# A change to a kernel

A Trainium2 kernel in Tile. Each change is traced through the code before it is run; then its result is given, and at the end why.

## The inputs

From the reference program:

~~~python
D_MODEL = 1024
BATCH = 1
SEQ = 512
DEPTH = 2
DEC_BATCH = 8
DEC_SEQ = 4
PAST_LEN = 4096
PAGE_SIZE = 128
N_MIXERS = 2
N_GDN = (DEPTH + 1) // 2
N_SSD = DEPTH // 2
CONV_W = 4
NORM_EPS = 1e-6
GDN_HEADS = 8
GDN_DK = 128
GDN_DV = 128
GDN_QK = GDN_HEADS * GDN_DK
GDN_VW = GDN_HEADS * GDN_DV
GDN_CONV_DIM = 2 * GDN_QK + GDN_VW
GDN_IN = GDN_CONV_DIM + GDN_VW + 2 * GDN_HEADS
GDN_CHUNK = 64
SSD_EXPAND = 2
SSD_DI = SSD_EXPAND * D_MODEL
SSD_HEADDIM = 64
SSD_HEADS = SSD_DI // SSD_HEADDIM
SSD_GROUPS = 4
SSD_DSTATE = 128
SSD_CONV_DIM = SSD_DI + 2 * SSD_GROUPS * SSD_DSTATE
SSD_IN = SSD_DI + SSD_CONV_DIM + SSD_HEADS
SSD_CHUNK = 64
D_FF = ((8 * D_MODEL + 3 * 256 - 1) // (3 * 256)) * 256
kernel_name = 'hybrid_gdn_ssd_decoder_step'
F32 = jnp.float32
_drawn_inputs = setup_inputs
def setup_inputs(seed: int = 0) -> dict:
    key = jax.random.key(seed)
    ks = iter(jax.random.split(key, 40))
    def nrm(shape, scale):
        return jax.random.normal(next(ks), shape, F32) * scale
    def dt_bias_init(shape):
        dt = jnp.exp(jax.random.uniform(next(ks), shape, F32, math.log(1e-3), math.log(0.1)))
        return dt + jnp.log(-jnp.expm1(-dt))
    def a_log_init(shape):
        return jnp.log(jax.random.uniform(next(ks), shape, F32, 1.0, 16.0))
    def gain(shape):
        return 1.0 + nrm(shape, 0.02)
    return {
        'x_prompt': nrm((BATCH, SEQ, D_MODEL), 1.0),
        'x_sample': nrm((DEC_BATCH, DEC_SEQ, D_MODEL), 1.0),
        'state_gdn_S': nrm((N_GDN, DEC_BATCH, GDN_HEADS, GDN_DK, GDN_DV), 0.05),
        'state_gdn_conv': nrm((N_GDN, DEC_BATCH, CONV_W - 1, GDN_CONV_DIM), 1.0),
        'state_ssd_h': nrm((N_SSD, DEC_BATCH, SSD_HEADS, SSD_HEADDIM, SSD_DSTATE), 0.1),
        'state_ssd_conv': nrm((N_SSD, DEC_BATCH, CONV_W - 1, SSD_CONV_DIM), 1.0),
        'mix_pre_norm': gain((DEPTH, D_MODEL)),
        'mix_post_norm': gain((DEPTH, D_MODEL)),
        'ffn_pre_norm': gain((DEPTH, D_MODEL)),
        'ffn_post_norm': gain((DEPTH, D_MODEL)),
        'gdn_w_in': nrm((N_GDN, D_MODEL, GDN_IN), D_MODEL ** -0.5),
        'gdn_conv_w': nrm((N_GDN, CONV_W, GDN_CONV_DIM), CONV_W ** -0.5),
        'gdn_A_log': a_log_init((N_GDN, GDN_HEADS)),
        'gdn_dt_bias': dt_bias_init((N_GDN, GDN_HEADS)),
        'gdn_norm_w': gain((N_GDN, GDN_DV)),
        'gdn_w_out': nrm((N_GDN, GDN_VW, D_MODEL), GDN_VW ** -0.5),
        'ssd_w_in': nrm((N_SSD, D_MODEL, SSD_IN), D_MODEL ** -0.5),
        'ssd_conv_w': nrm((N_SSD, CONV_W, SSD_CONV_DIM), CONV_W ** -0.5),
        'ssd_conv_b': nrm((N_SSD, SSD_CONV_DIM), 0.02),
        'ssd_dt_bias': dt_bias_init((N_SSD, SSD_HEADS)),
        'ssd_A_log': a_log_init((N_SSD, SSD_HEADS)),
        'ssd_D': 1.0 + nrm((N_SSD, SSD_HEADS), 0.1),
        'ssd_norm_w': gain((N_SSD, SSD_DI)),
        'ssd_w_out': nrm((N_SSD, SSD_DI, D_MODEL), SSD_DI ** -0.5),
        'ffn_w_gate': nrm((DEPTH, D_MODEL, D_FF), D_MODEL ** -0.5),
        'ffn_w_up': nrm((DEPTH, D_MODEL, D_FF), D_MODEL ** -0.5),
        'ffn_w_down': nrm((DEPTH, D_FF, D_MODEL), D_FF ** -0.5),
    }
def setup_inputs(seed=0):
    import zlib
    import numpy as np
    out = dict(_drawn_inputs(seed))
    spreads = {}
    factors = {}
    for name, (base, spread) in spreads.items():
        noise = np.random.default_rng([zlib.crc32(name.encode()), seed]).standard_normal(out[name].shape)
        drawn = base * np.exp(spread * noise) if base else spread * noise
        out[name] = __import__('jax').numpy.asarray(drawn.astype(out[name].dtype))
    for name, factor in factors.items():
        out[name] = (out[name] * factor).astype(out[name].dtype)
    return out
~~~

## The kernel

This version passes the check below. Parts that the changes do not touch are left out, as marked.

~~~python
from contextlib import ExitStack
import concourse.bass as bass
from concourse import mybir
F32 = mybir.dt.float32
F32R = mybir.dt.float32r
I32 = mybir.dt.int32
AF = mybir.ActivationFunctionType
ALU = mybir.AluOpType
PSUM = bass.MemoryType.PSUM
DRAM = bass.MemoryType.DRAM
P = 128
D = 1024
KD = D // P
SEQ = 512
NB = 8
TS = 4
T = SEQ + NB * TS
H2 = T // 2
TQ = H2 // 4
# ... lines 20 to 32 left out
RAWW = 3 + SEQ + NB * 7
# ... lines 34 to 56 left out
D_GT = 2.0
D_INV = 1
D_MG = 3
D_S1 = 0.8
D_S2 = 1.2
D_X3 = 3.0
D_BT = 1.5
D_B0 = 0.0
T_G = 5
T_F = 4
T_S = 5
BIG = 1.0e30
C_ID, C_U, C_MP, C_ONE, C_UB, C_OB, C_MS = 0, 128, 256, 384, 512, 544, 576
C_OQ, C_QQ, C_I4, C_SM, C_BM, C_SEL = 608, 640, 672, 704, 736, 744
C_SQ = 752
C_N = 816
def constants():
# ... lines 74 to 85 left out
    same = j[:, None] // TS == j[None, :] // TS
# ... lines 87 to 90 left out
    for n in range(32):
        b, t = divmod(n, TS)
        e, q = divmod(b, 4)
        c[32 * q + TS * e + t, C_SQ + n] = 1.0
        c[32 * q + 2 * TS + TS * e + t, C_SQ + 32 + n] = 1.0
    for h in range(3):
        c[32 * h:32 * h + 32, C_BM:C_BM + 8] = j[:, None] // TS == np.arange(8)[None, :]
# ... lines 98 to 106 left out
def _program(nc, tc, io, es):
    V, S, G, PE = nc.vector, nc.scalar, nc.gpsimd, nc.tensor
# ... lines 109 to 174 left out
    st = State()
    st.x = [None, None]
    st.xh = [None, None]
    st.xl = [None, None]
    st.r = [None, None]
    st.ready = [False, False]
    st.turn = 0
    st.free = [False, False]
    st.stage = 0
    st.held = [[], []]
    def half(i):
        return slice(i * H2, (i + 1) * H2)
    def load_x(hf, n):
        for k in range(0, KD, n):
            dma(st.x[hf][:, k:k + n], io["xT"][:, k:k + n, half(hf)])
    for hf in range(2):
        st.x[hf] = act.tile([P, KD, H2], F32, tag="x", name="x")
# ... lines 192 to 207 left out
    def split(hi, lo, src):
        S.activation(out=hi, in_=src, func=AF.Copy)
        V.tensor_tensor(out=lo, in0=src, in1=hi.bitcast(F32), op=ALU.subtract)
# ... lines 211 to 233 left out
    def product(ps, w, ah, al, first=True, last=True, k0=0):
# ... lines 235 to 271 left out
    def emit(u, fine=False, wide=False):
# ... lines 273 to 277 left out
        ps = mmt(wide)
        ah, al = operand(hf)
        k0 = 0
        ws = pieces(srcs)
# ... lines 282 to 317 left out
        for u, ps in zip(us, banks):
# ... lines 319 to 326 left out
        S.activation(out=a, in_=src, func=AF.Copy)
        S.activation(out=h2, in_=src, func=AF.Copy)
        V.tensor_tensor(out=lo, in0=src, in1=a.bitcast(F32), op=ALU.subtract)
    def scaled_split(hi, lo, src, w):
        S.activation(out=hi, in_=src, func=AF.Copy, scale=w)
        V.scalar_tensor_tensor(out=lo, in0=src, scalar=w, in1=hi.bitcast(F32),
                               op0=ALU.mult, op1=ALU.subtract)
    def rsqrt(src, eps):
# ... lines 335 to 337 left out
        V.tensor_scalar(out=x, in0=src, scalar1=eps, scalar2=None, op0=ALU.add)
        V.tensor_scalar(out=y.bitcast(I32), in0=x.bitcast(I32), scalar1=-0.5, scalar2=float(0x5F3759DF),
                        op0=ALU.mult, op1=ALU.add)
        V.tensor_scalar(out=h, in0=x, scalar1=-0.5, scalar2=None, op0=ALU.mult)
        V.tensor_tensor(out=t, in0=y, in1=y, op=ALU.mult)
        V.tensor_tensor(out=t, in0=t, in1=x, op=ALU.mult)
        V.tensor_scalar(out=u, in0=t, scalar1=0.375, scalar2=-1.25, op0=ALU.mult, op1=ALU.add)
        V.tensor_tensor(out=u, in0=u, in1=t, op=ALU.mult)
        V.scalar_tensor_tensor(out=y, in0=u, scalar=1.875, in1=y, op0=ALU.add, op1=ALU.mult)
        V.tensor_tensor(out=t, in0=y, in1=y, op=ALU.mult)
        V.tensor_tensor(out=t, in0=t, in1=h, op=ALU.mult)
        V.scalar_tensor_tensor(out=y, in0=t, scalar=1.5, in1=y, op0=ALU.add, op1=ALU.mult)
        return y, x
    def spread(y):
        dg = sqp.tile([P, H2], F32, tag="sq", name="dg", bufs=NSQ)[0:TQ].rearrange("p (j t) -> p j t", j=4)
        V.tensor_tensor(out=dg, in0=ident[0:TQ, 0:TQ].unsqueeze(1).to_broadcast([TQ, 4, TQ]),
                        in1=y.unsqueeze(2).to_broadcast([TQ, 4, TQ]), op=ALU.mult)
        r = bank("r")[:, 0:H2]
# ... lines 356 to 358 left out
        ps = bank("ms")[0:TQ, 0:4]
# ... lines 360 to 365 left out
    xdram = dram.tile([2, P, KD, H2], F32, name="xdram")
    class Squares:
        def __init__(self, lag=1):
            self.acc = sqp.tile([P, H2], F32, tag="acc", name="acc", bufs=2)
            self.n, self.lag, self.late = 0, lag, []
        def square(self, src):
            if self.n == 0:
                S.activation(out=self.acc, in_=src, func=AF.Square)
            else:
                t = sqp.tile([P, H2], F32, tag="sq", name="sq", bufs=NSQ)
                S.activation(out=t, in_=src, func=AF.Square)
                self.add(self.lag - 1)
                self.late.append(t)
            self.n += 1
        def add(self, left):
            while len(self.late) > left:
                V.tensor_tensor(out=self.acc, in0=self.acc, in1=self.late.pop(0), op=ALU.add)
        def sum(self):
            self.add(0)
            return self.acc
    class Pre:
        def __init__(self, hf, kind, layer, free=False):
            self.hf, self.free, self.x = hf, free, st.x[hf]
            self.w = lambda k: nrm[:, kind, layer, k:k + 1]
            self.ss = Squares(2 if free else 1)
            self.xh = act.tile([P, KD, H2], F32R, tag="x", name="xh")
            self.xl = act.tile([P, KD, H2], F32R, tag="x", name="xl")
            st.xh[hf], st.xl[hf] = self.xh, self.xl
            st.r[hf], st.free[hf] = None, free
        def square(self, k):
            x = self.x[:, k, :]
            if self.free:
                scaled_split(self.xh[:, k, :], self.xl[:, k, :], x, self.w(k))
            self.ss.square(x)
        def end(self):
            if self.free:
# ... lines 402 to 407 left out
            if self.free:
                st.r[self.hf] = sqp.tile([P, H2], F32, tag="sq", name="r", bufs=NSQ)
                S.activation(out=st.r[self.hf], in_=r, func=AF.Copy)
                while st.held[self.hf]:
                    done, ps = st.held[self.hf].pop(0)
                    done(self.hf, ps)
                return
            for k in range(KD):
                t = sqp.tile([P, H2], F32, tag="sq", name="xn", bufs=NSQ)
# ... lines 417 to 419 left out
    def scaled(out, ps, hf):
        if st.free[hf]:
# ... lines 422 to 427 left out
    class Post:
# ... lines 429 to 433 left out
        def tile(self, m):
            def done(hf, ps):
                if self.ss[hf] is None:
                    self.ss[hf] = Squares()
                self.ss[hf].square(ps)
                S.activation(out=self.fw(m, hf), in_=ps, func=AF.Copy,
                             scale=nrm[:, self.kind, self.layer, m:m + 1])
                if self.ss[hf].n == KD:
                    flow.start(self.finish(hf), D_FIN[st.stage])
            return done
        def finish(self, hf):
            y = rsq(self.ss[hf].sum(), self.e, None if self.extra is None else self.extra[:, half(hf)])
# ... lines 446 to 449 left out
            for k in range(KD):
# ... lines 451 to 453 left out
                E.tensor_tensor(out=x[:, k, :], in0=x[:, k, :], in1=f, op=ALU.add)
# ... lines 455 to 467 left out
    from_dram = [io["xT"][:, :, half(0)], io["xT"][:, :, half(1)]]
    def reload_x(hf, src):
        x = act.tile([P, KD, H2], F32, tag="x", name="x")
        dma(x, src)
        st.x[hf] = x
    def carve(t, n, h):
        return [t[:, i * 5 * h:(i + 1) * 5 * h].rearrange("p (c h) -> p c h", h=h) for i in range(n)]
    def softplus(scratch, y):
        e, z, q = scratch
        S.activation(out=e, in_=y, func=AF.Abs)
        S.activation(out=e, in_=e, func=AF.Exp, scale=-1.0)
        V.tensor_scalar(out=z, in0=e, scalar1=2.0, scalar2=None, op0=ALU.add)
        V.reciprocal(out=z, in_=z)
        V.tensor_tensor(out=z, in0=z, in1=e, op=ALU.mult)
        V.tensor_tensor(out=e, in0=z, in1=z, op=ALU.mult)
        V.tensor_scalar(out=q, in0=e, scalar1=1.0 / 17, scalar2=None, op0=ALU.mult)
        for n in (15, 13, 11, 9, 7, 5, 3):
            V.scalar_tensor_tensor(out=q, in0=q, scalar=1.0 / n, in1=e, op0=ALU.add, op1=ALU.mult)
        V.tensor_scalar(out=q, in0=q, scalar1=1.0, scalar2=2.0, op0=ALU.add, op1=ALU.mult)
        V.tensor_tensor(out=q, in0=q, in1=z, op=ALU.mult)
        V.scalar_tensor_tensor(out=q, in0=y, scalar=0.0, in1=q, op0=ALU.max, op1=ALU.add)
        return q
    class Conv:
        def __init__(self, rp, key, bias):
            self.rp, self.key = rp, key
            self.w = const.tile([P, 24, 4], F32, tag="cw" + key, name="cw")
            self.b = None
            if bias:
                self.b = const.tile([P, 24], F32, tag="cb" + key, name="cb")
            self.hist = self.rp.tile([P, 24, NB, 3], F32, tag="hist", name="hist", bufs=1)
            self.cp = self.rp.tile([P, 24, 3], F32, tag="cp", name="cp", bufs=1)
            self.cs = self.hist
            self.raw, self.Y = {}, {}
        def load(self):
            dma(self.w, io[self.key + "_cw"])
            if self.b is not None:
                dma(self.b, io[self.key + "_cb"])
            dma(self.hist, io[self.key + "_hist"])
        def done(self, m, after):
            w = self.w[:, m]
            bias = 0.0 if self.b is None else self.b[:, m:m + 1]
            def f(hf, ps):
                if hf == 0:
                    R = self.rp.tile([P, RAWW], F32, tag="raw", name="raw")
                    self.raw[m] = R
                    Y = self.rp.tile([P, T], F32, tag="conv", name="conv")
                    self.Y[m] = Y
                    G.memset(R[:, 0:3], 0.0)
                    rs = R[:, 515:RAWW].rearrange("p (b t) -> p b t", t=7)
                    G.tensor_copy(out=rs[:, :, 0:3], in_=self.hist[:, m])
                    if st.free[0]:
                        scaled(R[:, 3:3 + H2], ps, 0)
                        ps = R[:, 3:3 + H2]
                    S.activation(out=Y[:, half(0)], in_=ps, func=AF.Identity, scale=w[:, 3:4], bias=bias)
                    if not st.free[0]:
                        S.activation(out=R[:, 3:3 + H2], in_=ps, func=AF.Copy)
                    return
                R = self.raw.pop(m)
                rs = R[:, 515:RAWW].rearrange("p (b t) -> p b t", t=7)
                Y = self.Y.pop(m)
                Ys = Y[:, SEQ:T].rearrange("p (b t) -> p b t", t=TS)
                sampled = ps[:, SEQ - H2:H2].rearrange("p (b t) -> p b t", t=TS)
                if st.free[1]:
                    r = st.r[1]
                    V.tensor_tensor(out=R[:, 3 + H2:515], in0=ps[:, 0:SEQ - H2], in1=r[:, 0:SEQ - H2], op=ALU.mult)
                    V.tensor_tensor(out=rs[:, :, 3:7], in0=sampled,
                                    in1=r[:, SEQ - H2:H2].rearrange("p (b t) -> p b t", t=TS), op=ALU.mult)
                    S.activation(out=Y[:, H2:SEQ], in_=R[:, 3 + H2:515], func=AF.Identity, scale=w[:, 3:4], bias=bias)
                    S.activation(out=Ys, in_=rs[:, :, 3:7], func=AF.Identity, scale=w[:, 3:4], bias=bias)
                else:
                    S.activation(out=R[:, 3 + H2:515], in_=ps[:, 0:SEQ - H2], func=AF.Copy)
                    S.activation(out=rs[:, :, 3:7], in_=sampled, func=AF.Copy)
                    S.activation(out=Y[:, half(1)], in_=ps, func=AF.Identity, scale=w[:, 3:4], bias=bias)
                G.tensor_copy(out=self.cp[:, m], in_=R[:, 512:515])
                G.tensor_copy(out=self.cs[:, m], in_=rs[:, :, 4:7])
                for j in range(3):
                    V.scalar_tensor_tensor(out=Y[:, 0:SEQ], in0=R[:, j:j + SEQ], scalar=w[:, j:j + 1],
                                           in1=Y[:, 0:SEQ], op0=ALU.mult, op1=ALU.add)
                    V.scalar_tensor_tensor(out=Ys, in0=rs[:, :, j:j + TS], scalar=w[:, j:j + 1],
                                           in1=Ys, op0=ALU.mult, op1=ALU.add)
                after(m, Y)
            return f
        def close(self, key):
            dma(io[key + "_cp"], self.cp)
            dma(io[key + "_cs"], self.cs)
    def chunk(c):
        return slice(c * P, (c + 1) * P)
    def updates(where, items):
        of = None
        for left, rows, last, src, dst, j in items:
# ... lines 558 to 568 left out
            for b in range(4):
                V.scalar_tensor_tensor(out=s0[:, b, :], in0=s0[:, b, :], scalar=last[:, 4 * j + b:4 * j + b + 1],
                                       in1=ps[:, chunk(b)], op0=ALU.mult, op1=ALU.add)
            dma(dst[:, q, :], s0)
            yield 0.22, PACE
        st.updated = True
    def gdn():
# ... lines 576 to 584 left out
        conv = Conv(raws, "g", False)
        H = 8
# ... lines 587 to 598 left out
        def load_small():
            conv.load()
# ... lines 601 to 613 left out
        Gm = one.tile([P, 5, H], F32, name="Gm")
        hd = [State() for _ in range(H)]
        pr = [State() for _ in range(NP)]
        def rows(dst, src):
# ... lines 618 to 623 left out
            for c in range(NC):
                dma(dst[:, chunk(c)], gt[8 * c:8 * c + 8, 0:P])
            dma(dst[:, SEQ:T], gt[0:8, P:P + 32])
        def ba_done(hf, ps):
            scaled(ba[:, half(hf)], ps[0:64], hf)
# ... lines 629 to 631 left out
            for c in range(NC):
                PE.matmul(b[:, 16 * c:16 * c + 16], lhsT=ba[:, chunk(c)], rhs=I4[0:64, 0:16], start=True, stop=True)
# ... lines 634 to 637 left out
            V.tensor_tensor(out=y[:, :, 0:8], in0=cb[:, :, 8:16],
                            in1=gdt.unsqueeze(1).to_broadcast([P, 5, H]), op=ALU.add)
# ... lines 640 to 642 left out
            S.activation(out=eA, in_=gA, func=AF.Exp)
# ... lines 644 to 653 left out
            V.tensor_tensor(out=Gm, in0=Gc, in1=sp[:, :, 8:16], op=ALU.add)
            rows(gd, Gc)
            flow.start(decay(0), D_DEC0)
            S.activation(out=neG, in_=Gc, func=AF.Exp)
            rows(egd, neG)
            V.tensor_scalar(out=neG, in0=neG, scalar1=-1.0, scalar2=None, op0=ALU.mult)
        def decay(p):
            for h in (2 * p, 2 * p + 1):
# ... lines 662 to 667 left out
                for c in range(NC):
                    V.scalar_tensor_tensor(out=d.E[:, c, :], in0=gr[:, chunk(c)], scalar=Gm[:, c, h:h + 1],
                                           in1=maskP, op0=ALU.subtract, op1=ALU.min)
                V.scalar_tensor_tensor(out=d.Es, in0=gr[0:32, SEQ:T], scalar=Gm[0:32, 4, h:h + 1], in1=maskS,
                                       op0=ALU.subtract, op1=ALU.min)
                yield 0.0, 1.0
            for d in hd[2 * p:2 * p + 2]:
                S.activation(out=d.E, in_=d.E, func=AF.Exp)
                S.activation(out=d.Es, in_=d.Es, func=AF.Exp)
                d.decay = True
        def k_after(m, Y):
            h = m - 8
            p, e = divmod(h, 2)
            d = hd[h]
            d.k = t544("kT")
            S.activation(out=d.k, in_=Y, func=AF.Silu)
            if e == 0:
                pr[p].ssk = sm.tile([P, 2, 5], F32, tag="ssk", name="ssk")
                G.memset(pr[p].ssk, 1.0)
                pr[p].rk2 = sm.tile([P, 2, 5], F32, tag="rk2", name="rk2")
                pr[p].Us = sm.tile([64, 32], F32, tag="Us", name="Us")
                pr[p].inv = 0
            flow.start(k_task(h), D_KT)
        def k_task(h):
# ... lines 692 to 694 left out
            for c in range(NC):
                PE.transpose(kt[:, chunk(c)], d.k[:, chunk(c)], ident)
            kk = dbank("kk")
            for c in range(NC):
                PE.matmul(kk[:, chunk(c)], lhsT=d.k[:, chunk(c)], rhs=d.k[:, chunk(c)],
# ... lines 700 to 705 left out
            for c in range(NC):
                S.activation(out=jk, in_=kt[:, chunk(c)], func=AF.Square, accum_out=ssk[:, e, c:c + 1])
# ... lines 708 to 710 left out
            V.tensor_scalar(out=r2, in0=ssk[:, e, :], scalar1=1e-6, scalar2=None, op0=ALU.add)
            V.reciprocal(out=r2, in_=r2)
            yield lambda: getattr(d, "decay", False)
            d.M = tokt("M")
            for c in range(NC):
                V.scalar_tensor_tensor(out=d.M[:, c, :], in0=kk[:, chunk(c)], scalar=r2[:, c:c + 1],
# ... lines 717 to 727 left out
            V.tensor_reduce(out=cf[0:32, 4:5], in_=d.Es.rearrange("p (b t) -> p t b", t=TS)[:, TS - 1, :],
                            axis=mybir.AxisListType.X, op=ALU.add)
# ... lines 730 to 737 left out
        def invert(p):
# ... lines 739 to 761 left out
            for step in range(3):
# ... lines 763 to 770 left out
                V.tensor_tensor(out=rhs, in0=I2, in1=ps[0:64, 0:32], op=ALU.subtract)
                for j in range(14 - 5 * step, 9 - 5 * step, -1):
# ... lines 773 to 776 left out
                    V.tensor_reduce(out=X[:, j, j + 1:16], in_=t, axis=mybir.AxisListType.X, op=ALU.add,
# ... lines 778 to 787 left out
        def merge(p):
            Dt = tok.tile([P, 2, NC, P], F32, tag="Dt", name="Dt", bufs=2)
            G.memset(Dt, 0.0)
            Y = tokt("Y").rearrange("p (e t) (c i) -> p e t c i", t=2, i=32)
            for t in range(2):
                for e in range(2):
                    for b in range(4):
                        dma(Y[32 * b:32 * b + 32, e, t],
# ... lines 796 to 803 left out
            for e, c in ec:
                for b in blk:
                    PE.matmul(ps[b, e, c], lhsT=Mm[b, e, c], rhs=Y[b, e, 1, c], start=True, stop=True)
# ... lines 807 to 810 left out
            for e, c in ec:
                for b in blk:
                    PE.matmul(ps[b, e, 0, c], lhsT=Tm[b, e, c], rhs=Y[b, e, 0, c], start=True, stop=True)
                for b in blk:
                    PE.matmul(ps[b, e, 1, c], lhsT=Y[b, e, 0, c], rhs=Tm[b, e, c], start=True, stop=True)
            V.tensor_tensor(out=Y, in0=Y, in1=ps, op=ALU.subtract)
            yield 1.0, 1.0
            for b in blk:
                G.tensor_copy(out=Dt[b, :, :, b], in_=Y[b, :, 0])
            Dm = tok.tile([P, 2, NC, 64], F32, tag="Dm", name="Dm", bufs=1)[0:64]
            G.memset(Dm[0:32, :, :, 32:64], 0.0)
            for b in blk[0:2]:
                G.tensor_copy(out=Dm[b, :, :, b], in_=Y[b, :, 1])
# ... lines 824 to 826 left out
            for e, c in ec:
                for a, b in (blk[0:2], blk[2:4]):
                    PE.matmul(pb[b, e, c], lhsT=M[e][a, c, b], rhs=Y[a, e, 1, c], start=True, stop=True)
# ... lines 830 to 832 left out
            for e, c in ec:
                for a, b in (blk[0:2], blk[2:4]):
                    PE.matmul(px[a, e, c], lhsT=B1[b, e, c], rhs=Y[b, e, 0, c], start=True, stop=True)
            for e, c in ec:
                PE.matmul(px[blk[1], e, c], lhsT=Y[blk[1], e, 0, c], rhs=B1[blk[1], e, c],
                          start=True, stop=True)
            S.activation(out=Dt[blk[0], :, :, blk[1]], in_=px[blk[0]], func=AF.Copy, scale=-1.0)
            S.activation(out=Dm[blk[1], :, :, 0:32], in_=px[blk[1]], func=AF.Copy, scale=-1.0)
            S.activation(out=Dt[blk[2], :, :, blk[3]], in_=px[blk[2]], func=AF.Copy, scale=-1.0)
# ... lines 842 to 852 left out
            S.activation(out=Dt[0:64, :, :, 64:128], in_=ps[0:64], func=AF.Copy, scale=-1.0)
            yield 0.9, 1.0
            pr[p].Dt = Dt
        def q_after(m, Y):
            h = m
            d = hd[h]
            d.q = t544("qT")
            S.activation(out=d.q, in_=Y, func=AF.Silu)
            d.gr = t544("eg")
            dma(d.gr, egd[h].partition_broadcast(P))
            d.el = late.tile([P, 12], F32, tag="el", name="el")
            G.tensor_copy(out=d.el[:, 0:4], in_=d.gr[:, P - 1:SEQ:P])
            G.tensor_copy(out=d.el[:, 4:12], in_=d.gr[:, SEQ + TS - 1:T:TS])
            flow.start(q_task(h), D_QT)
        def q_task(h):
# ... lines 868 to 872 left out
            for c in range(NC):
                PE.matmul(qk[:, chunk(c)], lhsT=d.k[:, chunk(c)], rhs=q[:, chunk(c)],
                          start=True, stop=True)
            for c in range(NC):
                V.scalar_tensor_tensor(out=d.E[:, c, :], in0=qk[:, chunk(c)], scalar=r2[:, c:c + 1],
# ... lines 878 to 881 left out
            if e == 0:
                pr[p].qs2 = sm.tile([P, H2], F32, tag="qs2", name="qs2", bufs=3)
            ps = dbank("qss")
            for hf in range(2):
                r0 = 64 * e + 32 * hf
                PE.matmul(ps[r0:r0 + 32, 0:H2], lhsT=cst[:, C_QQ:C_QQ + 32], rhs=sq[:, half(hf)],
                          start=True, stop=True)
            PE.matmul(ps[0:32, 288:320], lhsT=d.k[:, SEQ:T], rhs=q[:, SEQ:T], start=True, stop=True)
            V.tensor_copy(out=pr[p].qs2[64 * e:64 * e + 64], in_=ps[64 * e:64 * e + 64, 0:H2])
            V.scalar_tensor_tensor(out=d.Es, in0=ps[0:32, 288:320], scalar=r2[0:32, 4:5], in1=d.Es,
                                   op0=ALU.mult, op1=ALU.mult)
            V.tensor_tensor(out=q, in0=q, in1=d.gr, op=ALU.mult)
            yield 0.5, 1.5
            d.qe = True
        def v_after(m, Y):
            h = m - 16
            v = t544("vT")
            S.activation(out=v, in_=Y, func=AF.Silu)
            flow.start(v_task(h, v), D_VT)
        def v_task(h, v):
            d = hd[h]
            p, e = divmod(h, 2)
            yield lambda: hasattr(pr[p], "irk")
            irk = pr[p].irk[:, e, :]
            vt = dbank("vtok")
            for c in range(NC):
                PE.transpose(vt[:, chunk(c)], v[:, chunk(c)], ident)
# ... lines 909 to 934 left out
        def scan(h):
# ... lines 936 to 939 left out
            for c in range(NC):
# ... lines 941 to 943 left out
                else:
                    PE.matmul(ps[:, 0:P], lhsT=d.k[:, chunk(c)], rhs=St, start=True, stop=True)
                    r = sm.tile([P, P], F32, tag="r", name="r", bufs=3)
                    V.scalar_tensor_tensor(out=r, in0=ps[:, 0:P], scalar=neG[:, c, h:h + 1],
                                           in1=d.v[:, c, :], op0=ALU.mult, op1=ALU.add)
# ... lines 949 to 954 left out
                Sn = sm.tile([P, P], F32, tag="S", name="S", bufs=4)
                if c == 0:
                    V.tensor_copy(out=Sn, in_=ps[:, 2 * P:3 * P])
                else:
                    V.scalar_tensor_tensor(out=Sn, in0=St, scalar=d.el[:, c:c + 1],
                                           in1=ps[:, 2 * P:3 * P], op0=ALU.mult, op1=ALU.add)
                if c:
                    PE.matmul(ps[:, 3 * P:], lhsT=St, rhs=d.q[:, chunk(c)], start=True, stop=False)
                PE.matmul(ps[:, 3 * P:], lhsT=w, rhs=d.E[:, c, :], start=c == 0, stop=True)
                St = Sn
                S.activation(out=o[:, chunk(c)], in_=ps[:, 3 * P:], func=AF.Copy)
# ... lines 966 to 968 left out
        def sample(h):
# ... lines 970 to 981 left out
            for e2 in range(2):
                for off, src in ((0, d.k), (2 * TS, d.q)):
                    G.tensor_copy(out=kqm[:, 4 * e2:4 * e2 + 4, off + TS * e2:off + TS * e2 + TS],
                                  in_=src[:, SEQ + 16 * e2:SEQ + 16 * e2 + 16].rearrange("p (b t) -> p b t", t=TS))
# ... lines 986 to 995 left out
            r = sm.tile([64, P], F32, tag="rs", name="rs", bufs=1)
            V.scalar_tensor_tensor(out=r[re], in0=ps[0:32, 0:P], scalar=neG[0:32, 4, h:h + 1], in1=d.vs,
                                   op0=ALU.mult, op1=ALU.add)
# ... lines 999 to 1002 left out
            w = sm.tile([32, P], F32, tag="ws", name="ws", bufs=1)
# ... lines 1004 to 1012 left out
        def o_norm(p):
            ds = hd[2 * p:2 * p + 2]
            ps = bank("oss")
            for e, d in enumerate(ds):
# ... lines 1017 to 1019 left out
                for hf in range(2):
                    r0 = 64 * e + 32 * hf
                    PE.matmul(ps[r0:r0 + 32, 0:H2], lhsT=cst[:, C_OQ:C_OQ + 32], rhs=sq[:, half(hf)],
                              start=True, stop=True)
            a = sqp.tile([P, H2], F32, tag="sq", name="oar", bufs=NSQ)
            V.tensor_tensor(out=a, in0=ps[:, 0:H2], in1=pr[p].qs2, op=ALU.add)
# ... lines 1026 to 1041 left out
            for e, d in enumerate(ds):
# ... lines 1043 to 1047 left out
                else:
                    for hf in range(2):
                        rb = spread(y.rearrange("p (j g) -> p g j", g=4)[:, 2 * e + hf])
                        o = d.o[:, half(hf)]
# ... lines 1052 to 1056 left out
        def z_done(h):
            def f(hf, ps):
                z = og[h // 4][:, h % 4, :]
                if st.free[hf]:
                    scaled(z[:, half(hf)], ps, hf)
                    ps = z[:, half(hf)]
                S.activation(out=z[:, half(hf)], in_=ps, func=AF.Silu)
# ... lines 1064 to 1150 left out
    def ffn(layer, last, before, lx, items, kept=None):
# ... lines 1152 to 1154 left out
        gt = [[[g1.tile([P, NL, H2], F32R, name=f"ga{i}{j}")] for j in range(2)] for i in range(2)]
# ... lines 1156 to 1158 left out
        def gate_done(m):
            def f(hf, ps):
                t = ev.tile([P, H2], F32, tag="sg", name="sg", bufs=3)
                V.tensor_tensor(out=t, in0=ps, in1=st.r[hf], op=ALU.mult)
                S.activation(out=t, in_=t, func=AF.Silu)
# ... lines 1164 to 1166 left out
        def up_done(m):
            def f(hf, ps):
                t = sg.pop((m, hf))
# ... lines 1170 to 1183 left out
        for i, u in enumerate(us):
            flow.until(lambda: st.ready[u[1]])
            if before is not None and (u[1] if kept is None else i == 4 * NL):
# ... lines 1187 to 1189 left out
                for i in range(2):
                    for j in range(2):
                        gt[i][j].append(g2.tile([P, KFF - NL, H2], F32R, name=f"gb{i}{j}"))
# ... lines 1193 to 1195 left out
        fw = [act.tile([P, KD, H2], F32, tag="x", name="fw") for _ in range(2)]
        post = Post(3, layer, lambda m, hf: fw[hf][:, m, :])
        class Next(Pre if not last else State):
            def square(self, k):
                if not last:
                    return super().square(k)
                dma(io["yT"][:, k, half(self.hf)], st.x[self.hf][:, k, :])
# ... lines 1203 to 1224 left out
    def ssd():
# ... lines 1226 to 1238 left out
        conv = Conv(raws, "s", True)
        conv.load()
        H = 32
# ... lines 1242 to 1256 left out
        Ac = cone.tile([P, 5, H], F32, name="Ac")
        Gm = cone.tile([P, 5, H], F32, name="sGm")
        coef = cone.tile([P, 5, H], F32, name="coef")
        el = cone.tile([P, NC, H], F32, name="sel")
        def rows(dst, src):
# ... lines 1262 to 1267 left out
            for c in range(NC):
                dma(dst[:, chunk(c)], at[32 * c:32 * c + 32, 0:P])
            dma(dst[:, SEQ:T], at[0:32, P:P + 32])
        def dt_done(hf, ps):
# ... lines 1272 to 1274 left out
            scaled(dtT[:, half(hf)], ps[0:64], hf)
# ... lines 1276 to 1278 left out
            for c in range(NC):
                PE.matmul(b[:, 32 * c:32 * c + 32], lhsT=dtT[:, chunk(c)], rhs=I4[0:64], start=True, stop=True)
# ... lines 1281 to 1283 left out
            V.tensor_tensor(out=y[:, 0:4, :], in0=b[:, 0:P].rearrange("p (c h) -> p c h", h=H),
                            in1=sdt.unsqueeze(1).to_broadcast([P, NC, H]), op=ALU.add)
            V.tensor_tensor(out=y[0:32, 4, :], in0=b[0:32, P:P + 32], in1=sdt[0:32], op=ALU.add)
            dt = softplus(carve(t544("sscr"), 3, H), y)
            eA = cone.tile([P, H], F32, name="seA")
            S.activation(out=eA, in_=sA, func=AF.Exp)
# ... lines 1290 to 1296 left out
            PE.matmul(b[:, 0:P], lhsT=Umat, rhs=al, start=True, stop=True)
            PE.matmul(b[0:32, P:P + 32], lhsT=Ub, rhs=a[0:32, 4, :], start=True, stop=True)
            PE.matmul(b[:, 160:288], lhsT=ones, rhs=al, start=True, stop=True)
            PE.matmul(b[0:32, 288:320], lhsT=Ob, rhs=a[0:32, 4, :], start=True, stop=True)
            G.memset(Ac[:, 4, :], 0.0)
            V.tensor_copy(out=Ac[:, 0:4, :], in_=b[:, 0:P].rearrange("p (c h) -> p c h", h=H))
            V.tensor_copy(out=Ac[0:32, 4, :], in_=b[0:32, P:P + 32])
            V.tensor_tensor(out=Gm, in0=Ac, in1=dt, op=ALU.subtract)
            G.memset(coef[:, 4, :], 0.0)
            lb = b[:, 160:288].rearrange("p (c h) -> p c h", h=H)
            V.tensor_tensor(out=coef[:, 0:4, :], in0=lb, in1=Gm[:, 0:4, :], op=ALU.subtract)
            V.tensor_tensor(out=coef[0:32, 4, :], in0=b[0:32, 288:320], in1=Gm[0:32, 4, :],
                            op=ALU.subtract)
            S.activation(out=coef, in_=coef, func=AF.Exp)
            S.activation(out=el, in_=lb, func=AF.Exp)
            rows(ad, Ac)
            S.activation(out=Ac, in_=Ac, func=AF.Exp)
            rows(ead, Ac)
            dt_done.ok = True
        gp = [State() for _ in range(4)]
        pr = [State() for _ in range(16)]
        for g in gp:
            g.h0 = []
        def b_after(m, Y):
            g = gp[m - 16]
            g.B = t544("Bf")
            S.activation(out=g.B, in_=Y, func=AF.Silu)
            flow.start(b_task(g), 4.0)
        def b_task(g):
            bt = dbank("btok")
            for c in range(NC):
                PE.transpose(bt[:, chunk(c)], g.B[:, chunk(c)], ident)
            bs = dbank("bsm")
            PE.transpose(bs[0:32, 0:P], g.B[:, SEQ:T], ident)
            g.Bt = tokt("Bt")
            S.activation(out=g.Bt, in_=bt.rearrange("p (c k) -> p c k", k=P), func=AF.Copy)
            g.B3 = late.tile([96, P], F32R, tag="B3", name="B3", bufs=4)
            stack(g.B3, bs[0:32, 0:P], False)
            yield 0.6, 1.0
        def c_after(m, Y):
            g = gp[m - 20]
            g.C = t544("Cf")
            S.activation(out=g.C, in_=Y, func=AF.Silu)
            flow.start(c_task(m - 20), 6.0)
        def load_h0(gi, n):
            h0 = gp[gi].h0
            for b in range(len(h0), min(n, NB)):
                h0.append(big.tile([P, 512], F32, tag="h0T", name="h0T", bufs=NH0))
                dma(h0[b], io["s_h0T"][b, :, 512 * gi:512 * gi + 512])
            return h0
        def c_task(gi):
# ... lines 1348 to 1350 left out
            for c in range(NC):
                PE.matmul(ps[:, chunk(c)], lhsT=g.B[:, chunk(c)], rhs=g.C[:, chunk(c)],
                          start=True, stop=True)
            p2 = dbank("cbs")
            PE.matmul(p2[0:32, 0:32], lhsT=g.B[:, SEQ:T], rhs=g.C[:, SEQ:T], start=True, stop=True)
            g.CB = wp.tile([P, T], F32, tag="CB", name="CB")
            V.tensor_tensor(out=g.CB[:, 0:SEQ].rearrange("p (c k) -> p c k", k=P),
                            in0=ps.rearrange("p (c k) -> p c k", k=P),
                            in1=Umat.unsqueeze(1).to_broadcast([P, NC, P]), op=ALU.mult)
            G.memset(g.CB[:, SEQ:T], 0.0)
            V.tensor_tensor(out=g.CB[0:32, SEQ:T], in0=p2[0:32, 0:32], in1=Ub, op=ALU.mult)
            g.cb = True
            V.tensor_copy(out=cm.rearrange("p (b k) -> p b k", k=36)[:, :, 0:TS],
                          in_=g.C[:, SEQ:T].rearrange("p (b t) -> p b t", t=TS))
# ... lines 1365 to 1378 left out
            for j in range(4):
                PE.transpose(ps[:, chunk(j)], yo[:, chunk(j)], ident)
# ... lines 1381 to 1390 left out
        def w_task(m):
            g = gp[m // 4]
            ws = [pr[m], pr[m + 1]]
            W = wp.tile([P, 4, T], F32, tag="W", name="W")
            for n in range(4):
                d, h = ws[n // 2], 2 * m + n
                if n % 2 == 0:
                    d.ep = t544("ep")
                ar = t544("ar")
                dma(ar, ad[h].partition_broadcast(P))
                e = 64 * (n % 2)
                dma(d.ep[e:e + 64], ead[h].partition_broadcast(64))
                yield 0.0, 2.0
                for c in range(NC):
                    V.tensor_scalar(out=W[:, n, chunk(c)], in0=ar[:, chunk(c)], scalar1=Gm[:, c, h:h + 1],
                                    scalar2=88.0, op0=ALU.subtract, op1=ALU.min)
                V.tensor_scalar(out=W[:, n, SEQ:T], in0=ar[:, SEQ:T], scalar1=Gm[:, 4, h:h + 1],
                                scalar2=88.0, op0=ALU.subtract, op1=ALU.min)
                yield 0.0, 0.6
            S.activation(out=W, in_=W, func=AF.Exp)
            yield 0.0, 1.5
            yield lambda: hasattr(g, "cb")
            for n in range(4):
                V.tensor_tensor(out=W[:, n], in0=W[:, n], in1=g.CB, op=ALU.mult)
                if n % 2:
                    d = ws[n // 2]
                    d.W = W[:, n - 1:n + 1]
                    d.w = True
                yield 0.0, 0.9
        def x_after(m, Y):
            xf = t544("xf")
            S.activation(out=xf, in_=Y, func=AF.Silu)
            flow.start(x_task(m, xf), D_XT)
        def x_task(m, xf):
            gi, mj = divmod(m, 4)
            d, g = pr[m], gp[gi]
            y = ys[gi][:, mj, :]
            xp = dbank("xtok")
            for c in range(NC):
                PE.transpose(xp[:, chunk(c)], xf[:, chunk(c)], ident)
            ps = dbank("xsm")
            PE.transpose(ps[0:32, 0:P], xf[:, SEQ:T], ident)
# ... lines 1433 to 1435 left out
            V.tensor_tensor(out=xw.rearrange("p c (e k) -> p c e k", k=64),
                            in0=xp.rearrange("p (c e k) -> p c e k", e=2, k=64),
                            in1=coef[:, 0:NC, 2 * m:2 * m + 2].unsqueeze(3).to_broadcast([P, NC, 2, 64]),
# ... lines 1439 to 1442 left out
            V.tensor_tensor(out=xws.rearrange("p (e k) -> p e k", k=64),
                            in0=xts.rearrange("p (e k) -> p e k", k=64),
                            in1=coef[0:32, 4, 2 * m:2 * m + 2].unsqueeze(2).to_broadcast([32, 2, 64]),
# ... lines 1446 to 1450 left out
            for c in range(NC):
                PE.matmul(up[:, chunk(c)], lhsT=g.Bt[:, c, :], rhs=xw[:, c, :], start=True, stop=True)
            hT = []
            for c in range(NC):
# ... lines 1455 to 1457 left out
                else:
                    for e in range(2):
                        r = slice(64 * e, 64 * e + 64)
                        V.scalar_tensor_tensor(out=t[:, r], in0=hT[-1][:, r],
                                               scalar=el[:, c, 2 * m + e:2 * m + e + 1],
                                               in1=up[:, c * P + 64 * e:c * P + 64 * e + 64],
                                               op0=ALU.mult, op1=ALU.add)
                hT.append(t)
            dma(io["s_hp"][:, chunk(m)], hT[3])
# ... lines 1467 to 1471 left out
            for c in range(NC):
                for e in range(2):
                    r = slice(64 * e, 64 * e + 64)
                    PE.matmul(yd[r, chunk(c)], lhsT=xt[:, c, r], rhs=d.W[:, e, chunk(c)], start=True, stop=True)
            for e in range(2):
                r = slice(64 * e, 64 * e + 64)
                PE.matmul(yo[r, 384:416], lhsT=xts[:, r], rhs=d.W[0:32, e, SEQ:T], start=True, stop=True)
            for c in range(1, NC):
                PE.matmul(yo[:, (c - 1) * P:c * P], lhsT=hT[c - 1], rhs=g.C[:, chunk(c)],
                          start=True, stop=True)
            V.scalar_tensor_tensor(out=y[:, 0:SEQ], in0=xf[:, 0:SEQ], scalar=Dc[:, m:m + 1], in1=yd,
                                   op0=ALU.mult, op1=ALU.add)
            V.scalar_tensor_tensor(out=y[:, SEQ:T], in0=xf[:, SEQ:T], scalar=Dc[:, m:m + 1],
                                   in1=yo[:, 384:416], op0=ALU.mult, op1=ALU.add)
# ... lines 1486 to 1489 left out
            V.tensor_tensor(out=y[:, P:T], in0=y[:, P:T], in1=t1[:, P:T], op=ALU.add)
            d.y = y
            d.last = late.tile([P, NB], F32, tag="last", name="last", bufs=16)
            G.tensor_copy(out=d.last, in_=ep[:, SEQ + TS - 1:T:TS])
            d.done = True
        sz = {}
        def z_done(m):
            def f(hf, ps):
                if hf == 0:
                    sz[m] = t544("sz")
                t = sz[m][:, half(hf)]
                if st.free[hf]:
                    scaled(t, ps, hf)
                    ps = t
                S.activation(out=t, in_=ps, func=AF.Silu)
# ... lines 1505 to 1507 left out
        def gate(m):
            gi, mj = divmod(m, 4)
            t = sz.pop(m)
# ... lines 1511 to 1519 left out
            V.tensor_tensor(out=yacc, in0=yacc, in1=t, op=ALU.add)
        W = io["s_w"]
        tiles = [([io["s_wdt"]], dt_done)]
        bt = lambda g: ([W[16 + g]], conv.done(16 + g, b_after))
        ct = lambda g: ([W[20 + g]], conv.done(20 + g, c_after))
        xt_ = lambda m: ([W[m]], conv.done(m, x_after))
        zt = lambda m: ([io["s_wz"][m]], z_done(m))
        xs = {}
        for n in SORDER.split():
            i = int(n[1:])
            tiles.append({"x": xt_, "z": zt, "B": bt, "C": ct}[n[0]](i))
# ... lines 1531 to 1550 left out
        conv.close("s")
# ... lines 1552 to 1554 left out
        for hf in range(2):
            for j in range(2):
                if hf == 0:
                    a = act.tile([P, KD, H2], F32R, tag="x", name="yh")
                    b = act.tile([P, KD, H2], F32R, tag="x", name="yl")
                else:
                    a = yp.tile([P, KD, H2], F32R, tag="y", name="yh")
                    b = yp.tile([P, KD, H2], F32R, tag="y", name="yl")
                yh[hf, j], yl[hf, j] = a, b
                for k in range(8):
                    m = 8 * j + k
                    src = ys[m // 4][:, m % 4, half(hf)]
# ... lines 1567 to 1570 left out
        post = Post(1, 1, lambda m, hf: fw[m][:, half(hf)], 1e-12, yacc)
# ... lines 1572 to 1581 left out
def host_inputs(inputs):
# ... lines 1583 to 1586 left out
    x = np.concatenate([f("x_prompt").reshape(SEQ, D), f("x_sample").reshape(NB * TS, D)], 0)
# ... lines 1588 to 1649 left out
def kernel(**inputs):
# ... lines 1651 to 1655 left out
    io = {n: nc.dram_tensor(n + "_in", a.shape, F32, kind="ExternalInput").ap() for n, a in arrays.items()}
    for n, s in OUTS.items():
        io[n] = nc.dram_tensor(n + "_out", s, F32, kind="ExternalOutput").ap()
# ... lines 1659 to 1662 left out
~~~

## The check

Each version is built for the chip and then run in the instruction-level simulator with its race detector on. The run must end, and the outputs must be finite and agree with the reference within bounds. A version can fail by a data race, a semaphore race, a deadlock, NaN or inf, wrong values, a read of memory that it has not written, or a refusal by the build. The simulator fills memory that was never written with NaN and refuses most reads of bytes that still belong to an earlier tile. Tile gives a tile its slot at its first write; tiles of one tag take their slots in the order in which the code first writes them, while other ready work may be reordered; a deadlock over slots is found when the kernel is built.

## Change 1, to the kernel above

~~~diff
--- before.py
+++ after.py
@@ -61,6 +61,7 @@
 D_S2 = 1.2
 D_X3 = 3.0
 D_BT = 1.5
+D_W1 = 0.6
 D_B0 = 0.0
 T_G = 5
 T_F = 4
@@ -1301,12 +1302,12 @@
             G.memset(Ac[:, 4, :], 0.0)
             V.tensor_copy(out=Ac[:, 0:4, :], in_=b[:, 0:P].rearrange("p (c h) -> p c h", h=H))
             V.tensor_copy(out=Ac[0:32, 4, :], in_=b[0:32, P:P + 32])
-            V.tensor_tensor(out=Gm, in0=Ac, in1=dt, op=ALU.subtract)
+            V.tensor_tensor(out=Gm, in0=dt, in1=Ac, op=ALU.subtract)
             G.memset(coef[:, 4, :], 0.0)
             lb = b[:, 160:288].rearrange("p (c h) -> p c h", h=H)
-            V.tensor_tensor(out=coef[:, 0:4, :], in0=lb, in1=Gm[:, 0:4, :], op=ALU.subtract)
+            V.tensor_tensor(out=coef[:, 0:4, :], in0=lb, in1=Gm[:, 0:4, :], op=ALU.add)
             V.tensor_tensor(out=coef[0:32, 4, :], in0=b[0:32, 288:320], in1=Gm[0:32, 4, :],
-                            op=ALU.subtract)
+                            op=ALU.add)
             S.activation(out=coef, in_=coef, func=AF.Exp)
             S.activation(out=el, in_=lb, func=AF.Exp)
             rows(ad, Ac)
@@ -1400,18 +1401,22 @@
                 dma(ar, ad[h].partition_broadcast(P))
                 e = 64 * (n % 2)
                 dma(d.ep[e:e + 64], ead[h].partition_broadcast(64))
-                yield 0.0, 2.0
+                d.ar = getattr(d, "ar", []) + [ar]
+                yield 0.0, 0.5
+            yield 0.0, 2.0
+            for n in range(4):
+                d, h = ws[n // 2], 2 * m + n
+                ar = d.ar[n % 2]
                 for c in range(NC):
-                    V.tensor_scalar(out=W[:, n, chunk(c)], in0=ar[:, chunk(c)], scalar1=Gm[:, c, h:h + 1],
-                                    scalar2=88.0, op0=ALU.subtract, op1=ALU.min)
-                V.tensor_scalar(out=W[:, n, SEQ:T], in0=ar[:, SEQ:T], scalar1=Gm[:, 4, h:h + 1],
-                                scalar2=88.0, op0=ALU.subtract, op1=ALU.min)
-                yield 0.0, 0.6
-            S.activation(out=W, in_=W, func=AF.Exp)
-            yield 0.0, 1.5
+                    S.activation(out=W[:, n, chunk(c)], in_=ar[:, chunk(c)], func=AF.Exp,
+                                 bias=Gm[:, c, h:h + 1])
+                S.activation(out=W[:, n, SEQ:T], in_=ar[:, SEQ:T], func=AF.Exp, bias=Gm[:, 4, h:h + 1])
+                if n % 2:
+                    yield 0.0, D_W1
             yield lambda: hasattr(g, "cb")
             for n in range(4):
-                V.tensor_tensor(out=W[:, n], in0=W[:, n], in1=g.CB, op=ALU.mult)
+                V.scalar_tensor_tensor(out=W[:, n], in0=W[:, n], scalar=1e38, in1=g.CB, op0=ALU.min,
+                                       op1=ALU.mult)
                 if n % 2:
                     d = ws[n // 2]
                     d.W = W[:, n - 1:n + 1]
~~~

### Trace

1. The diff, hunk by hunk.
 - Hunk 1 adds the constant `D_W1 = 0.6`, used only as a yield delay.
 - Hunk 2 flips the sign of the SSD tile `Gm` (`[P, 5, 32]`, name `sGm`) to `dt - Ac`, and changes both `coef` lines from subtract to add.
 - Hunk 3a changes `w_task`: the four `ar` tiles from `t544("ar")` are kept in a list `d.ar` on `pr[m]` and `pr[m + 1]`, and the yields change.
 - Hunk 3b replaces five VectorE `tensor_scalar` per `n` and one whole-tile Exp with five ScalarE Exp per `n`, four with `bias=Gm[:, c, h:h + 1]` and the tail's with `bias=Gm[:, 4, h:h + 1]`.
 - Hunk 3c turns the multiplication by `g.CB` into `min 1e38`, then `mult`.

2. Does the sign flip keep `coef`? Before: `coef = lb - (Ac - dt)`, so `lb + dt - Ac`. After: `lb + (dt - Ac)`. Rounded subtraction is symmetric in sign, so `dt - Ac` is exactly the negative of the old value and the sum is bit-equal. The sampled part uses `b[0:32, 288:320]` with `Gm[0:32, 4, :]` and changes the same way. Each instruction still has at most one PSUM tensor input (`lb` or `b`), with `Gm` in SBUF. The write of `Ac` precedes the write of `Gm`, and Tile orders read after write. The later in-place `S.activation(out=Ac, in_=Ac, func=AF.Exp)` comes after the read of `Ac` in code, as before.

3. Is another reader of `Gm` left with the old sign? The printed SSD readers are the two `coef` lines and `w_task`, all changed. GDN has its own `Gm` inside `gdn()`, with `ALU.subtract` in `decay`; it is a separate Python local and stays. Parts of `ssd` are left out, so an unseen reader cannot be excluded, but no printed one is missed.

4. Is the exponent the same? Before: `ar - Gm_old`, capped at 88, then Exp. After: `Exp(1.0 * ar + Gm_new)`. The Trainium skill's ScalarE page gives `func(scale * in + bias)` as one fused operation, so the argument equals the old one without the cap. The bias is a `[128, 1]` fp32 SBUF operand, which that page allows. For `n = 0, c = 0` the shapes are out `[128, 128]`, in `[128, 128]`, bias `[128, 1]`; for the tail, 512 to 544, they are `[128, 32]`. Five pieces cover 4 * 128 + 32 = 544 columns, so all of `W[:, n]` is written.

5. Are all bias bytes written? The instruction writing `Gm` covers the full `[P, 5, H]`. `Ac[:, 4, :]` is memset before its rows 0:32 are filled. The writer of `dt` in rows 32:128 of column 4 is unchanged, and the old code also read `Gm[:, 4, h:h + 1]` on all 128 partitions.

6. Does `d.ar` pair the right tile with the right head? For `m = 0`: `n = 0` gives `pr[0].ar = [ar0]`, `n = 1` gives `[ar0, ar1]`, and `n = 2, 3` do the same on `pr[1]`. The second loop takes `d.ar[n % 2]`: `n = 0` reads ar0, `n = 1` reads ar1, `n = 2` reads ar2 at index 0, `n = 3` reads ar3. `h = 2 * m + n` is recomputed. For `m = 14` the last is `pr[15].ar[1]` with head 31. Each `pr` object belongs to one pair, so the list does not grow past two if each even `m` is started once. `getattr` with a default is safe on first use.

7. Can keeping four `ar` tiles deadlock the slots? The first writes of the `ar` and `ep` tiles within one task are ar0, ep0, ar1, ar2, ep1, ar3, the same sequence as before. If fewer slots are free, ar3's load waits for an earlier `ar` to be released. The readers of ar0 need only ar0, `Gm` and the slot of `W`; they do not need ar3. Those reads come later in code, but ready work may be reordered past the waiting load, so this cycle does not close inside one task.

8. Between tasks: `W` needs a slot in `wp`, freed when `x_task` of an older pair has read `d.W`. If `xf` shares a tag with `ar` and is first written after these, a cycle could form. The definition of `t544`, the buffer counts and the driver lines after `tiles.append` are left out. The shorter yields, 0.5 in place of 2.0 plus 0.6, move the loads earlier relative to other tasks, so this remains an open risk and not a finding.

9. What happens where the exponent exceeds 88? In the masked part (column l before partition s), the argument is a positive sum of up to 127 decays. `ssd_A_log` gives A up to 16 and the biases give dt up to 0.1, so about 1.6 per step and some 200 over a chunk is reachable. Exp then gives +inf in `W`, where the old cap gave about 1.65e38. Does this become NaN? The next reader of `W` is the new instruction: `min(inf, 1e38) = 1e38`, then `1e38 * CB`. `CB` there is 0 through `in1=Umat`, so the product is 0. The min comes as `op0` on `in0`, before the multiplication, so inf never meets 0.

10. Do kept entries change? For s at or before l the argument is at most the logarithmic dt term, far under ln(1e38) = 87.5; the min does not bite. In the tail, columns 512:544, rows 32:128 of `CB` are 0 by `G.memset(g.CB[:, SEQ:T], 0.0)` and cross-sequence entries are 0 through `Ub`. A finite number times 0 is 0 there. 1e38 is below the fp32 maximum 3.4e38.

11. Is the transient inf itself a failure? It lies in an SBUF tile and is removed before any matmul. The stated check requires finite outputs. It does not print a rule about every intermediate value, and the Trainium skill does not say how a simulator treats an overflowing Exp. This is the largest remaining uncertainty.

12. Is the new VectorE instruction legal and ordered? `W[:, n]` and `g.CB` are both SBUF tiles starting at partition 0, with an fp32 immediate. `in0` and `out` are identical, as in the old multiplication. `g.CB` is guarded in emission by `yield lambda: hasattr(g, "cb")`. `d.W` and `d.w` are set after the multiplication of odd `n`, so `x_task` reads finished products; Tile draws the dependencies from ScalarE to VectorE.

13. Do the removed yields carry a condition? They were only delays, `0.0, 0.6` and `0.0, 1.5`. The `cb` condition stays. `Gm` must have been assigned and written in code before the second loop; the start of `w_task` is outside the printed lines, but the old loop read `Gm` after only one yield of 2.0, and the new one reads after 4 * 0.5 + 2.0 = 4.0, later.

14. Weighing. Signs, indices, shapes and masks close. The riskiest new access is the Exp into `W` without its cap, closed by `op0=ALU.min` ahead of `op1=ALU.mult` with a zeroed `CB`. Left open are an inf that some intermediate check might refuse, and the changed interleaving over unseen slot counts. The forecast is a pass with moderate confidence.

Verdict before the run: it passes the check (chance of passing: 60 in 100).

### Result

The version produced NaN or inf.

~~~text
NonfiniteError: dt.float32@ar_12124_set:[[544, 128], [1, 128]]_acted has 163 nonfinite elements, 0.994873046875%
~~~

## Trying a fix

Steps 9 and 11 found this: the message's 163 nonfinite elements, 0.9949 percent of a 128 by 128 piece, are the overflowed output of the first ScalarE Exp over an `ar` piece. Each exponent has to be capped before that Exp; the later `op0=ALU.min` comes too late.

~~~diff
--- before.py
+++ after.py
@@ -1314,4 +1314,5 @@
             S.activation(out=Ac, in_=Ac, func=AF.Exp)
             rows(ead, Ac)
+            V.tensor_scalar(out=Ac, in0=Gm, scalar1=-1.0, scalar2=88.0, op0=ALU.mult, op1=ALU.add)
             dt_done.ok = True
         gp = [State() for _ in range(4)]
@@ -1408,4 +1409,9 @@
                 d, h = ws[n // 2], 2 * m + n
                 ar = d.ar[n % 2]
+                ac = ar[:, 0:SEQ].rearrange("p (c k) -> p c k", k=P)
+                V.tensor_tensor(out=ac, in0=ac, in1=Ac[:, 0:NC, h].unsqueeze(2).to_broadcast([P, NC, P]),
+                                op=ALU.min)
+                V.tensor_scalar(out=ar[:, SEQ:T], in0=ar[:, SEQ:T], scalar1=Ac[:, 4, h:h + 1], scalar2=None,
+                                op0=ALU.min)
                 for c in range(NC):
                     S.activation(out=W[:, n, chunk(c)], in_=ar[:, chunk(c)], func=AF.Exp,
~~~

With `ar` capped at `88 - Gm`, the argument of Exp stays at 88 up to rounding, so about 1.65e38 at most; kept entries below the cap are unchanged, and the bias stays on ScalarE. `Ac` is reused after `rows(ead, Ac)`, so no new tile is needed. The risks are a left-out later reader of `Ac` and a slot or ordering fault that the first failure hid. Both look smaller than the fault that is closed. Chance of passing: 77 in 100.

The patched version passed the check.

The run confirms that a cap before the Exp cures the fault; the patched version was not run on a chip. The message does not bear out the cause's "first ScalarE Exp": it names one `ar` piece and no order among the Exps. The patch gives up part of the move to ScalarE, with two VectorE instructions per `n` again, which together cover all 544 columns. The later `min` at `1e38` is left, now unneeded. That no left-out line reads the reused `Ac` is a guess, as the forecast grants.

## Why change 1 failed

The rule is printed under the check: beside asking for finite outputs, it lists "NaN or inf" by itself among the ways in which a version fails. The message applies it to an activation's result, before any later instruction. The passing kernel was protected by `scalar2=88.0, op0=ALU.subtract, op1=ALU.min` ahead of its Exp.

On a chip (not run) likely only the checker objects: if Exp gives +inf, `min` makes it 1e38 and `g.CB` multiplies it by 0. The ScalarE page says exp overflows far positive but does not give the value returned for a large finite input, nor does a page give `min` of inf.

The trace in hindsight. Step 11 went wrong, and step 14 leaned on it. Step 9 had the event exactly: "Exp then gives +inf in `W`". Step 11 then said the check "does not print a rule about every intermediate value". But the check lists "NaN or inf" as a failure, apart from its demand that the outputs be finite. With that line taken to cover an activation's result, step 9 alone decided the case.

The assumption was that removing inf before any matmul is enough.

The slot question left open in step 8 is not what the message reports. The patched version keeps the four `ar` tiles and the shorter yields and passed, so no deadlock over them arose in it.

To carry over. When a change moves a clamp from before an Exp to after it, work out the largest unclamped argument, including entries a mask will drop; under a check that counts inf on the way, the later clamp comes too late.
